# A change to a kernel

A Trainium2 kernel in raw Bass. Each change is traced through the code before it is run; then its result is given, and at the end why.

## The inputs

From the reference program:

~~~python
D_MODEL = 1024
BATCH = 1
SEQ = 512
DEPTH = 1
DEC_BATCH = 1
DEC_SEQ = 64
PAST_LEN = 512
CHUNK = 64
SB_HEAD_DIM = 64
SB_HEADS = D_MODEL // 128
SB_WIDTH = SB_HEADS * SB_HEAD_DIM
SB_QBLOCK = 128
LRU_WIDTH = D_MODEL // 2
LRU_BLOCKS = 8
LRU_BLOCK_DIM = LRU_WIDTH // LRU_BLOCKS
LRU_C = 8.0
CONV_W = 4
SSM_INNER = D_MODEL // 2
SSM_HEAD_DIM = 64
SSM_HEADS = SSM_INNER // SSM_HEAD_DIM
SSM_GROUPS = 2
SSM_HPG = SSM_HEADS // SSM_GROUPS
SSM_STATE = 128
SSM_CONV_DIM = SSM_INNER + 2 * SSM_GROUPS * SSM_STATE
MIX_WIDTH = SB_WIDTH + LRU_WIDTH + SSM_INNER
N_BRANCH = 3
IN_SPLITS = (SB_WIDTH, 2 * SB_WIDTH, 3 * SB_WIDTH,
             3 * SB_WIDTH + LRU_WIDTH, 3 * SB_WIDTH + 2 * LRU_WIDTH,
             3 * SB_WIDTH + 2 * LRU_WIDTH + SSM_INNER,
             3 * SB_WIDTH + 2 * LRU_WIDTH + SSM_INNER + SSM_CONV_DIM)
IN_PROJ_WIDTH = IN_SPLITS[-1] + SSM_HEADS
N_EXPERT_GROUPS = 4
EXPERTS_PER_GROUP = 8
N_EXPERTS = N_EXPERT_GROUPS * EXPERTS_PER_GROUP
~~~

The reference program's inputs, by name, type and shape:

~~~text
x_prompt: float32 [1, 512, 1024]
x_sample: float32 [1, 64, 1024]
cache_sb_k: float32 [1, 1, 512, 8, 64]
cache_sb_v: float32 [1, 1, 512, 8, 64]
state_lru_conv: float32 [1, 1, 3, 512]
state_lru_h: float32 [1, 1, 512]
state_ssm_conv: float32 [1, 1, 3, 1024]
state_ssm_h: float32 [1, 1, 8, 64, 128]
g_mix: float32 [1, 1024]
w_in: float32 [1, 1024, 4104]
w_gate: float32 [1, 1024, 3072]
b_gate: float32 [1, 3072]
w_branch_out: float32 [1, 1536, 1024]
w_out: float32 [1, 1024, 1024]
lru_conv_w: float32 [1, 4, 512]
lru_conv_b: float32 [1, 512]
lru_w_a: float32 [1, 8, 64, 64]
lru_b_a: float32 [1, 512]
lru_w_x: float32 [1, 8, 64, 64]
lru_b_x: float32 [1, 512]
lru_lambda: float32 [1, 512]
ssm_conv_w: float32 [1, 4, 1024]
ssm_conv_b: float32 [1, 1024]
ssm_dt_bias: float32 [1, 8]
ssm_a_log: float32 [1, 8]
ssm_d: float32 [1, 8]
ssm_norm_g: float32 [1, 512]
g_ffn: float32 [1, 1024]
w_router_group: float32 [1, 1024, 4]
b_router_group: float32 [1, 4]
w_router_expert: float32 [1, 1024, 32]
b_router_expert: float32 [1, 32]
w_expert_gate: float32 [1, 32, 1024, 512]
w_expert_up: float32 [1, 32, 1024, 512]
w_expert_down: float32 [1, 32, 512, 1024]
g_final: float32 [1024]
~~~

## The kernel

This version passes the check below. Parts that the changes do not touch are left out, as marked.

~~~python
from contextlib import ExitStack
import concourse.bass as bass
from concourse import mybir
F32 = mybir.dt.float32
F32R = mybir.dt.float32r
I32 = mybir.dt.int32
U32 = mybir.dt.uint32
ALU = mybir.AluOpType
ACT = mybir.ActivationFunctionType
AXX = mybir.AxisListType.X
P = 128
D = 1024
# ... lines 13 to 19 left out
NT = len(TT)
HEADS = 8
HD = 64
PAIRS = HEADS // 2
KB = SEQ // P
W = 512
WT = W // P
STATE = 128
GROUPS = 2
XBC = W + 2 * GROUPS * STATE
XT = XBC // P
CW = 4
GAP = CW - 1
TW = SEQ + GAP + DEC + 1
SAMP = SEQ + GAP
XP = TW + GAP
EPS = 1e-6
NEG = -1.0e30
BIG = 3.0e38
GELU_C = 0.7978845608028654
GELU_A = 0.044715
NG = 4
EPG = 8
NE = NG * EPG
DE = D // 2
BLK = 64
NA = T * 2
OVB = NA // (BLK + 1) + 1
OVB += OVB % 2
EPAIRS = NE // 2
OPAIRS = OVB // 2
NPC = EPAIRS + OPAIRS
PAR_ROWS = [("g_mix", 8), ("b_gate", 24), ("lru_conv_w", 16), ("lru_conv_b", 4), ("ssm_conv_w", 32),
            ("ssm_conv_b", 8), ("lru_b_a", 4), ("lru_b_x", 4), ("lru_lambda", 4), ("ssm_norm_g", 4),
            ("state_lru_h", 4)]
PAR = {}
_n = 0
for _name, _k in PAR_ROWS:
    PAR[_name] = _n
    _n += _k
NPAR = _n
NST = 36
TAILS = 80
SMALL = 1312
ARENA = 53200
ROUND = 12582912.0
DT_RAW, DT_EXP, DT_LOG, DT_END = 2, 3, 4, 6
TOK0 = 1024
UNITS = [("v",)] + [("in", 512 + P * i) for i in range(4)] + [("in", P * i) for i in range(4)]
UNITS += [("in", 3072 + P * i) for i in range(8)]
UNITS += [("in", 1536 + P * i) for i in range(8)] + [("in", 2560 + P * i) for i in range(4)]
GATE0 = len(UNITS)
for _b in range(3):
    for _c in range(KD):
        UNITS += [("gate", _b * D + _c * P)]
        if _c % 2 == 0:
            UNITS += [("branch", _b, _c // 2)]
        if (_b, _c) == (2, 1):
            UNITS += [("out", P * i) for i in range(4)]
OUTU = len(UNITS)
UNITS += [("out", P * i) for i in range(4, 8)]
UIX = {u: i for i, u in enumerate(UNITS)}
NSLOT = 4
ITEMS = [("v", 0, t, 0, 0) for t in range(NT)]
for _c in range(WT):
    ITEMS += [("k", _c, h, 1 + _c, 0) for h in range(2)]
for _c in range(WT):
    ITEMS += [("q", _c, h, 5 + _c, 0) for h in range(2)]
ITEMS += [("dt", 0, h, None, 0) for h in range(2)]
MIX0 = len(ITEMS)
for _c in range(XT):
    ITEMS += [("x", _c, h, 9 + _c, 0) for h in range(2)]
for _c in range(WT):
    ITEMS += [("r", _c, h, 17 + _c, 0) for h in range(2)]
for _c in range(WT):
    ITEMS += [("gb", _c, h, 21 + _c, 0) for h in range(2)]
for _u in range(2):
    ITEMS += [("z", _u, t, 25 + 2 * _u, 0) for t in range(NT)]
MIX1 = len(ITEMS)
for _b in range(3):
    for _c in range(KD):
        for _h in range(2):
# ... lines 102 to 108 stand in the diff
for _i, _it in enumerate(ITEMS):
    IDX[(_it[0],) + _it[1:3] + _it[5:]] = _i
FIRST_OF, LAST_OF = {}, {}
for _i, _it in enumerate(ITEMS):
    for _u in ((_it[3], _it[3] + 1) if _it[0] in "zo" else (_it[3],)):
        FIRST_OF.setdefault(_u, _i)
        LAST_OF[_u] = _i
OUT_EARLY = UIX[("out", 0)]
NVP = 4
NVD = 2
FIRST_SLOT = 2 * NSLOT
SLOT, BEFORE, ARRIVAL = {0: 0, 1: FIRST_SLOT, 2: FIRST_SLOT + 1}, {0: None, 1: None, 2: None}, {0: 1, 1: 1, 2: 1}
_in_slot = [0] * NSLOT
_arrived = [1, 1, 1, 1]
for _u in range(3, len(UNITS)):
    _free = [-1 if w is None else LAST_OF[w] for w in _in_slot]
    if OUT_EARLY <= _u < OUT_EARLY + 4:
        SLOT[_u], BEFORE[_u], ARRIVAL[_u] = NSLOT + _u - OUT_EARLY, None, 4
        continue
    if _u in (25, 27, OUTU, OUTU + 2):
        _s = min((0, 2), key=lambda s: max(_free[s], _free[s + 1]))
    elif _u in (26, 28, OUTU + 1, OUTU + 3):
        _s = SLOT[_u - 1] + 1
    else:
        _s = min(range(NSLOT), key=lambda s: _free[s])
    BEFORE[_u] = _in_slot[_s]
    SLOT[_u] = _s
    _in_slot[_s] = _u
    _arrived[_s] += 1
    ARRIVAL[_u] = _arrived[_s]
AHEAD = 3
SPLIT_AT = {u: FIRST_OF[u] - AHEAD for u, v in enumerate(UNITS) if u > 0 and (v[0] != "branch" or v[1] > 0)}
for _i in range(4):
    SPLIT_AT[OUT_EARLY + _i] = OUT0 - 20 + 4 * _i
    SPLIT_AT[OUTU + _i] = OUT0 + 1 + _i // 2
SPLITS = sorted(SPLIT_AT, key=lambda u: (SPLIT_AT[u], u))
SPLIT_NO = {u: NVP + n for n, u in enumerate(SPLITS)}
DRAINED = []
_cnt = [0, 0]
for _it in ITEMS:
    _e = 1 if _it[0] in DVE_KINDS else 0
    _cnt[_e] += 1
    DRAINED.append((_e, _cnt[_e]))
ATT = [("p", hp, kb) for hp in range(PAIRS) for kb in reversed(range(KB))]
ATT += [("d", 0, kb) for kb in reversed(range(PAST // P + 1))]
NATT = len(ATT)
def att_at(u):
    return (7 * u) // 4
JOBS = {}
def job(item, *what):
    JOBS.setdefault(item, []).append((what[0], what[1:]))
for _u in SPLITS:
    job(SPLIT_AT[_u], "split", _u)
for _t in range(2, NT):
    job(_t - 1, "x_turn", _t)
    job(_t - 1, "u_split", _t)
    if _t + 1 < NT:
        job(_t - 1, "x_norm", _t + 1)
job(NT, "params", 0)
for _i in range(4):
    job(IDX[("k", 0, 0)] + 3 + _i, "past_keys", _i)
for _i in range(NT):
    job(IDX[("q", 0, 0)] + 2 + _i, "keys_out", _i)
job(MIX0 + 1, "dt_turn", 0)
for _s in range(MIX1 - MIX0):
    for _u in range(NATT):
        if att_at(_u) + 3 == _s:
            job(MIX0 + _s, "att_values", _u)
    for _u in range(NATT):
        if att_at(_u) + 2 == _s:
            job(MIX0 + _s, "att_after", _u)
    for _u in range(NATT):
        if att_at(_u) == _s:
            job(MIX0 + _s, "att_scores", _u)
for _c in range(XT):
    job(IDX[("x", _c, 1)] + 1, "conv", _c)
for _c in range(WT):
    job(IDX[("r", _c, 1)] + 1, "conv", XT + _c)
for _u in range(NATT):
    job(MIX0 + att_at(_u), "att_soft", _u)
def mix3(s):
    return MIX1 + 2 * s
job(mix3(1), "state_in", 0)
for _i in range(XT):
    job(mix3(_i // 4), "silu", _i)
for _t in range(NT):
    job(mix3(2 + _t // 2), "ssm_turn", _t)
LRU0, SSD0 = 4, 22
for _c in range(WT):
    job(MIX1 + LRU0 + 4 * _c, "lru", _c)
    job(MIX1 + LRU0 + 4 * _c + 2, "lru_scan", _c)
for _c in range(NT):
    _s = MIX1 + SSD0 + 8 * _c
    job(_s, "ssd_decay", _c)
    job(_s + 2, "ssd_exp", _c)
    job(_s + 3, "ssd_mix", _c)
    job(_s + 5, "ssd_norm", _c)
    job(_s + 8, "ssd_turn", _c)
for _i, _s in enumerate((26, 28)):
    job(MIX1 + _s, "mix_split", 1, _i)
for _t, _s in enumerate((34, 40, 48, 56, 63)):
    job(MIX1 + _s, "mix_split", 2, _t)
for _c in range(KD):
    for _h in range(2):
        job(min(IDX[("b", _c, _h, 2)] + 2, OUT0), "merged_split", _c, _h)
job(MIX1 + SSD0 + 4, "tails_turn", 0)
# ... lines 215 to 221 stand in the diff
    job(_s + _l, "logits", _t)
    if _t < NT - 2:
        job(_s + 4, "pick_group", _t)
        job(_s + 5, "pick_first", _t)
        job(_s + 6, "pick_second", _t)
        job(_s + 7, "ranks", _t)
        job(_s + 7, "place_tile", _t)
    else:
        job(_s + 2, "pick_group", _t)
        job(_s + 3, "pick_first", _t)
_e = OUT0 + 4 * NT
for _w in (("pick_second", NT - 2), ("ranks", NT - 2), ("ffn_norm", NT - 1), ("place_tile", NT - 2), ("hots", 0, NT - 1),
           ("ffn_turn", NT - 1), ("logits", NT - 1), ("table", 0, NT - 1), ("pick_group", NT - 1),
           ("pick_first", NT - 1), ("pick_second", NT - 1), ("ranks", NT - 1), ("place_tile", NT - 1),
           ("hots", NT - 1, NT), ("table", NT - 1, NT), ("slots", 0), ("weights", 0)):
    job(_e, *_w)
NBANK = 4
NMIX = 2 + NT
NITEM = len(ITEMS)
for _i, _j in [(k, v) for k, v in JOBS.items() if k > NITEM]:
    JOBS.setdefault(NITEM, []).extend(_j)
    del JOBS[_i]
def trunk_and_experts(nc, a, o):
    ctx = ExitStack()
    with ctx:
        def sb(name, shape, dt=F32):
            return ctx.enter_context(nc.sbuf_tensor(name, shape, dt))
        def ps(name, shape):
            return ctx.enter_context(nc.psum_tensor(name, shape, F32))
        def sem(name):
            return ctx.enter_context(nc.semaphore(name))
        arena_at = -(-nc.sbuf_base // 32) * 32
        arena = sb("arena", [P, ARENA])
        cut = [0]
        def take(n):
            cut[0] += n
            assert cut[0] <= ARENA, cut[0]
            return cut[0] - n
        def at(off, *dims):
            n = 1
            for d in dims:
                n *= d
            v = arena[:, off:off + n]
            if len(dims) == 2:
                v = v.rearrange("p (a b) -> p a b", a=dims[0])
            if len(dims) == 3:
                v = v.rearrange("p (a b c) -> p a b c", a=dims[0], b=dims[1])
            return v
        def region(name, off, n, dt=F32R):
            return nc.alloc_sbuf_tensor_at(name, [P, n], dt, offset=arena_at + 4 * off)[:, :]
        ident, u_incl, u_strict, neg_l, neg_ones, ones, att_mask, ssd_mask = (
            at(take(P), P) for _ in range(8))
        cpar = at(take(NPAR), NPAR)
        cst = at(take(NST), NST)
        rowc = at(take(60), 60)
        tails = at(take(TAILS), TAILS)
        small = take(SMALL)
        gains_mix = region("gains_mix", take(KD), KD, F32)
        w_dt_off = take(KD * 8)
        w_dt = at(w_dt_off, KD, 8)
        h_off = take(NT * D)
        h = at(h_off, NT, D)
        merged_off = take(KD * T)
        ring_off = take(NSLOT * 2048)
        ring = region("ring", ring_off, NSLOT * 2048, F32)
        ring4 = [at(ring_off + 2048 * s, WT, 256) for s in range(NSLOT)]
        raw = [ring[:, 2048 * s:2048 * s + 1024].rearrange("p (k n) -> p k n", k=KD) for s in range(NSLOT)]
        raw4 = [ring[:, 2048 * s:2048 * s + 1024].rearrange("p (k n) -> p k n", k=WT) for s in range(NSLOT)]
        ring_flat = region("ring_r", ring_off, NSLOT * 2048)
        ring_r = ring_flat.rearrange("p (s k n) -> p s k n", s=2 * NSLOT, k=KD)
        ring_r4 = ring_flat.rearrange("p (s k n) -> p s k n", s=2 * NSLOT, k=WT)
        rest_r = [ring_r[:, 2 * s] for s in range(NSLOT)]
        high_r = [ring_r[:, 2 * s + 1] for s in range(NSLOT)]
        v_raw = ring[:, 0:4096].rearrange("p (k n) -> p k n", k=KD)
        v_rest = ring_flat[:, 0:4096].rearrange("p (k n) -> p k n", k=KD)
        v_high = ring_flat[:, 4096:8192].rearrange("p (k n) -> p k n", k=KD)
        front = cut[0]
        early_off = front + 2 * KD * T + WT * T
        early = region("early", early_off, NSLOT * 2048, F32)
        early_r = region("early_r", early_off, NSLOT * 2048).rearrange("p (s k n) -> p s k n", s=2 * NSLOT, k=KD)
# ... lines 302 to 494 left out
        ms = ps("ms", [P, 512])
# ... lines 496 to 500 left out
        names = """
# ... lines 502 to 507 left out
            tl_ps tl_r gm_r gains_in u2_r u2t_ps u2t_r lg_ps lg_r ids_r fexp_in fexp_r idx_r idx_seen over_c xg_in
            xt2_ps xt2_a xt2_d wu_in wd_in wl_in gate_done up_done gate_th gate_mul hid_r hidt_ps hidt_r down_a
            down_b yh_r yl_r hot_r sc_ps sc_r over_ps over_r fin_r fin_out dve_c pool_c sp_dve sp_act lru_pool side_dma""".split()
        S = {n: sem(n) for n in names}
# ... lines 512 to 651 left out
        def _(pe):
# ... lines 653 to 677 left out
            def item(n):
                it = ITEMS[n]
# ... lines 680 to 703 left out
                elif kind == "o":
                    o0, rows_n = TT[c]
                    if n == OUT0 + 1:
                        pe.wait_ge(S["mix_rest"], NMIX + 2 * KD)
                    out = bank[0:rows_n, 0:256].rearrange("p (a b) -> p a b", a=2)
                    for k in range(KD):
                        if n == OUT0:
# ... lines 711 to 868 left out
                for g in range(2):
                    for hh in range(2):
                        m = pe.matmul(zz[g][:, hh, 0:TW // 2], lru_w[:, g, c, :],
                                      xc[:, c, hh * (TW // 2):(hh + 1) * (TW // 2)], start=True, stop=True)
                m.then_inc(S["lru_ps"], 1)
            def ssd_decay(c):
                o0, n = TT[c]
                pe.wait_ge(S["td_r"], c + 1)
                if c == 0:
                    pe.wait_ge(S["lru_tr"], 2 * WT)
                else:
                    pe.wait_ge(S["m_r"], c)
                    pe.wait_ge(S["ea_r"], c)
                td = at(td_flat, HEADS, n)
                if n == P:
                    for b in range(2):
                        pe.matmul(za[:, b, :], ones[0:n, :], td[0:n, b * 4:(b + 1) * 4, :], start=True, stop=True)
                else:
                    pe.matmul(za[:, 0, :], ones[0:n, :], td[0:n, :, :], start=True, stop=True)
                pe.matmul(zb[0:n, 0, 256:264], u_incl[0:n, 0:n], dA[0:n, c, :], start=True, stop=True)
                lo, _ = tw_cols(c)
                for g in range(GROUPS):
                    m = pe.matmul(zb[0:n, 0, g * n:(g + 1) * n], xconv[:, 4 + g, lo:lo + n],
                                  xconv[:, 6 + g, lo:lo + n], start=True, stop=True)
                m.then_inc(S["dec_ps"], 1)
            def ssd_mix(c):
                o0, n = TT[c]
                lo, _ = tw_cols(c)
                pe.wait_ge(S["m_r"], c + 1)
                pe.wait_ge(S["xdd_r"], c + 1)
                if c == 0:
                    pe.wait_ge(S["turn_r"], 2 * NT)
                else:
                    pe.wait_ge(S["h_r"], c)
                    pe.wait_ge(S["oc_r"], c)
                    if c == NT - 1:
                        pe.wait_ge(S["so_r"], 1)
                m_sb = at(m_flat, HEADS, n)
                for hd in range(HEADS):
                    pe.matmul(zb[0:n, 1, hd * HD:(hd + 1) * HD], m_sb[0:n, hd, :], xdt[0:n, hd, :],
                              start=True, stop=True)
                if c > 0:
                    state = hT if c < NT - 1 else hS
                    for g in range(GROUPS):
                        pe.matmul(oa[0:n, g * 256:(g + 1) * 256], xconv[:, 6 + g, lo:lo + n],
                                  state[:, g * 256:(g + 1) * 256], start=True, stop=True)
                for g in range(GROUPS):
                    m = pe.matmul(ms[:, g * 256:(g + 1) * 256], b_tok[0:n, c, g * P:(g + 1) * P],
                                  xdd[0:n, 4 * g:4 * g + 4, :], start=True, stop=True)
                m.then_inc(S["mix_ps"], 1)
            def ssd_turn(c):
                o0, n = TT[c]
                pe.wait_ge(S["yn_r"], c + 1)
                if c == 0:
                    pe.wait_ge(S["tl_r"], 1)
                for j in range(WT):
                    m = pe.transpose(oa[:, j * P:j * P + n], y_sb[0:n, j * P:(j + 1) * P], ident[0:n, 0:n])
                m.then_inc(S["yt_ps"], 1)
            def tails_turn(_):
                pe.wait_ge(S["lru_h"], 2 * WT)
                pe.wait_ge(S["turn_r"], 2 * NT)
                pe.transpose(oa[0:TAILS, 0:P], tails, ident).then_inc(S["tl_ps"], 1)
            def state_out(i):
                pe.wait_ge(S["h_r"], NT - 1 + i)
                state = [hT, hS][i]
                for j in range(WT):
                    m = pe.transpose(ms[:, j * P:(j + 1) * P], state[:, j * P:(j + 1) * P], ident)
                m.then_inc(S["so_ps"], 1)
            def ffn_turn(t):
                o0, n = TT[t]
                z = zz[t % 2]
                pe.wait_ge(S["u2_r"], t + 1)
                if t >= 2:
                    pe.wait_ge(S["u2t_r"], t - 1)
                for k in range(KD):
                    m = pe.transpose(z[:, k // 4, (k % 4) * P:(k % 4) * P + n], u2[t % 2][0:n, k * P:(k + 1) * P],
                                     ident[0:n, 0:n])
                m.then_inc(S["u2t_ps"], 1)
            def logits(t):
                o0, n = TT[t]
# ... lines 949 to 954 stand in the diff
                                  start=k == 0, stop=k == KD - 1)
                m.then_inc(S["lg_ps"], 1)
            def scatter_last(parts):
                i = EPAIRS - 1
                for k in parts:
                    q, t = divmod(k, NT)
                    o0, n = TT[t]
                    if k == 0:
                        pe.wait_ge(S["hot_r"], i + 1)
                        pe.wait_ge(S["sc_r"], 2 * NT * i)
                    pe.wait_ge(S["yl_r"], 2 * i + q + 1)
                    if k >= NT:
                        pe.wait_ge(S["sc_r"], 2 * NT * i + k - NT + 1)
                    bank = last_bank(k)
                    half = slice(q * 512, (q + 1) * 512)
                    pe.matmul(bank[0:n, :], slot_hot[:, o0:o0 + n], y_high[:, half], start=True, stop=False)
                    pe.matmul(bank[0:n, :], slot_hot[:, o0:o0 + n], y_rest[:, half], start=False, stop=True
                              ).then_inc(S["sc_ps"], 1)
            def scatter(i, parts, behind=True):
                for k in parts:
                    q, t = divmod(k, NT)
                    o0, n = TT[t]
                    if k == 0:
                        pe.wait_ge(S["hot_r"], i + 1)
                        if behind:
                            pe.wait_ge(S["sc_r"], 2 * NT * i)
                    if k == 3:
                        pe.wait_ge(S["yl_r"], 2 * i + 2)
                    pe.wait_ge(S["yl_r"], 2 * i + q + 1)
                    if k >= NBANK:
                        pe.wait_ge(S["sc_r"], 2 * NT * i + k - NBANK + 1)
                    bank = add_bank(k)
                    half = slice(q * 512, (q + 1) * 512)
                    pe.matmul(bank[0:n, :], slot_hot[:, o0:o0 + n], y_high[:, half], start=True, stop=False)
                    pe.matmul(bank[0:n, :], slot_hot[:, o0:o0 + n], y_rest[:, half], start=False, stop=True
                              ).then_inc(S["sc_ps"], 1)
            def scatter_over(j):
                for k in range(2 * NT):
                    t, q = divmod(k, 2)
                    o0, n = TT[t]
                    if k == 0:
                        pe.wait_ge(S["hot_r"], EPAIRS + j + 1)
                    pe.wait_ge(S["yl_r"], 2 * (EPAIRS + j) + q + 1)
                    if k < 2:
                        pe.wait_ge(S["sc_r"], 2 * NT * (EPAIRS - 1) + NT)
                    else:
                        pe.wait_ge(S["over_r"], 2 * NT * j + k - 1)
                    half = slice(q * 512, (q + 1) * 512)
                    pe.matmul(pj[0:n, q, :], over_hot[:, o0:o0 + n], over_high[:, half], start=True, stop=False)
                    pe.matmul(pj[0:n, q, :], over_hot[:, o0:o0 + n], over_rest[:, half], start=False, stop=True
                              ).then_inc(S["over_ps"], 1)
                pe.wait_ge(S["over_r"], 2 * NT * (j + 1))
            def turn_rows(i, spare):
                pe.wait_ge(S["xg_in"], (i + 1) * 16)
                for k in range(KD):
                    z = oa if k < KD // 2 else ms
                    m = pe.transpose(z[:, (k % 4) * P:(k % 4 + 1) * P],
                                     xg.rearrange("s (p k) -> s k p", k=KD)[:, k, :], ident)
                m.then_inc(S["xt2_ps"], 1)
            def into(i, b, w, spare, done):
                for k in range(KD):
                    for j in range(2):
                        m = pe.matmul(za[j * BLK:(j + 1) * BLK, b, :], xT[spare][:, k, j * BLK:(j + 1) * BLK],
                                      w[:, j * KD + k, :], start=k == 0, stop=k == KD - 1)
                m.then_inc(S[done], 1)
            def gate(i, turn, spare):
                par, n_turn = turn
                pe.wait_ge(S["xt2_a"], i + 1)
                pe.wait_ge(S["xt2_d"], i + 1)
                pe.wait_ge(wg_in[par], (n_turn + 1) * 32)
                into(i, 0, w_g[par], spare, "gate_done")
            def down(i, q, ks, w):
                for k in ks:
                    for j in range(2):
                        m = pe.matmul(zb[j * BLK:(j + 1) * BLK, q, :], hidT[:, k, j * BLK:(j + 1) * BLK],
                                      w[:, j * (DE // P) + k, q * 512:(q + 1) * 512],
                                      start=k == 0, stop=k == DE // P - 1)
                if ks[-1] == DE // P - 1:
                    m.then_inc(S[("down_a", "down_b")[q]], 1)
            def expert_pair(i, spare, ahead=None, behind=2, over=None, last=False):
# ... lines 1035 to 1136 left out
        def _(act):
# ... lines 1138 to 1180 left out
            def item(n):
                it = ITEMS[n]
# ... lines 1183 to 1479 left out
        def _(dve):
# ... lines 1481 to 1542 left out
            def item(n):
                it = ITEMS[n]
# ... lines 1545 to 1789 left out
            def pick_group(t):
# ... lines 1791 to 1802 left out
                dve.tensor_tensor(lg[0:n, t, :], ms[0:n, t * 36:(t + 1) * 36], rowc[0:n, 24:60], ALU.add
                                  ).then_inc(S["lg_r"], 1)
                dve.wait_ge(S["lg_r"], t + 1)
# ... lines 1806 to 2059 left out
        def _(pool):
# ... lines 2061 to 2223 left out
            def item(n):
                it = ITEMS[n]
# ... lines 2226 to 2305 left out
~~~

## The check

Each version is built for the chip and then run in the instruction-level simulator with its race detector on. The run must end, and the outputs must be finite and agree with the reference within bounds. A version can fail by a data race, a semaphore race, a deadlock, NaN or inf, wrong values, a read of memory that it has not written, or a refusal by the build. The simulator fills memory that was never written with NaN and refuses most reads of bytes that still belong to an earlier tile.

## Change 1, to the kernel above

~~~diff
--- before.py
+++ after.py
@@ -102,7 +102,8 @@
             ITEMS += [("g", _c, _h, UIX[("gate", _b * D + _c * P)], 0, _b),
                       ("b", _c, _h, UIX[("branch", _b, _c // 2)], _c % 2, _b)]
 OUT0 = len(ITEMS)
-for _t in range(NT):
+ITEMS += [("o", t, q, UIX[("out", 256 * q)], 0) for qs in ((0, 1), (2, 3)) for t in range(2) for q in qs]
+for _t in range(2, NT):
     ITEMS += [("o", _t, q, UIX[("out", 256 * q)], 0) for q in range(4)]
 DVE_KINDS = ("k", "b", "o")
 IDX = {}
@@ -215,7 +216,7 @@
 job(MIX1 + SSD0 + 8 * 3 + 7, "state_out", 0)
 job(MIX1 + SSD0 + 8 * 4 + 7, "state_out", 1)
 for _t in range(NT - 1):
-    _s = OUT0 + 4 * (_t + 1)
+    _s = OUT0 + (4 * (_t + 1) if _t > 0 else 6)
     job(_s, "ffn_norm", _t)
     job(_s + 2, "ffn_turn", _t)
     _l = 3 if _t < NT - 2 else 2
@@ -949,6 +950,8 @@
                 if t == 0:
                     pe.wait_ge(S["side_dma"], 32)
                     pe.wait_ge(S["so_r"], 2)
+                if t == 1:
+                    pe.wait_ge(S["lg_r"], 1)
                 pe.wait_ge(S["u2t_r"], t + 1)
                 for k in range(KD):
                     m = pe.matmul(ms[0:n, t * 36:(t + 1) * 36], u2T[t % 2][:, k, 0:n], w_r[:, k, :],
~~~

### Trace

1. Hunks, in order.
   - Hunk 1 reorders the first eight "o" items. Positions OUT0+0..7 become (t,q) = (0,0),(0,1),(1,0),(1,1),(0,2),(0,3),(1,2),(1,3). Later tiles keep their order. IDX, FIRST_OF, LAST_OF, DRAINED and the projection banks follow from it.
   - Hunk 2 moves tile 0's `_s` from OUT0+4 to OUT0+6, and with it ffn_norm, ffn_turn, logits, the pick jobs, ranks and place_tile.
   - Hunk 3 makes PE wait for lg_r at 1 before logits(1), which writes PSUM tensor `ms`.

2. Weights for the reordered items. q uses units `UIX[("out", 256 * q)]` and the next one. q=2 and q=3 use OUTU..OUTU+3, first needed at OUT0+4 and OUT0+5 instead of OUT0+2 and OUT0+3. Their splits stay at `OUT0 + 1 + _i // 2`, so at OUT0+1 and OUT0+2, which is earlier than the need. LAST_OF of every out unit is still in tile 4, so SLOT, BEFORE and ARRIVAL come out the same. FIRST_OF is computed from the new list. SPLIT_AT overrides the out units, so SPLIT_NO is unchanged.

3. Can a special case by position now hit the wrong item? `n == OUT0` still means (0,0), and `n == OUT0 + 1` still means (0,1). The latter waits `mix_rest` at NMIX + 2*KD, the full count, so item OUT0+2, now tile 1, follows it on the PE queue. Reading tile 1 of the merged data two places sooner is covered by that wait.

4. Is row tile 0 complete when ffn_norm(0) is scheduled? Its last quarter is (0,3) at OUT0+5, and the job is at OUT0+6. Before, it was OUT0+3 and OUT0+4. Tile 1 ends at OUT0+7 and its job is at OUT0+8, as before. The distance is the same. The wait inside ffn_norm is in omitted lines. A fixed count of four drains there would be wrong for tile 0, while a lookup by IDX and DRAINED would be right. The printed lines do not decide this.

5. Job times by hand.
   - Tile 0: norm 6, turn 8, logits 9, group 10, first 11, second 12, ranks and place 13.
   - Tile 1: norm 8, turn 10, logits 11, group 12, first 13, second 14, ranks and place 15.
   - Tile 2: norm 12, turn 14, logits 15, group 16, first 17, second 18, ranks 19.
   - Tile 3: norm 16, turn and logits 18, group 18, first 19.

6. Does PE writing logits(1) meet DVE reading logits(0)? Both touch `ms`, which is [P, 512] fp32 and so one 2 KiB bank. The Trainium skill's PSUM page says a TensorE write and a VectorE read in one bank and quadrant collide even at different columns. The gap shrank from group(0) at 8 and logits(1) at 11 to 10 and 11. Hunk 3 covers it: the read `dve.tensor_tensor(lg[0:n, t, :], ms[0:n, ...` carries `.then_inc(S["lg_r"], 1)`, and PE waits for that value before the first matmul of logits(1). An increment attached to the engine instruction fires on completion, so the read is over.

7. Can that wait hang? PE at 11 needs DVE's group(0) at 10. The printed part of group(0) reads logits(0), issued by PE at 9. DVE's drains up to position 10 need PE items up to 10, all ahead of logits(1). At 10 the list holds pick_group(0) first and ffn_turn(1) second, because tile 0's jobs are appended first. No printed dependency points back to PE's position 11. lg_r is waited on as a lower bound and DVE raises it in tile order, so value 1 can only be tile 0.

8. logits(2) at 15 after group(1) at 12, and logits(3) at 18 after group(2) at 16, keep their positions. u2T alternates by `t % 2`; ffn_turn(2) still waits `u2t_r` at 1 before reusing zz[0]. logits(0) still waits so_r at 2, so the state transposes have left `ms`.

9. New interleaving: group(1) at 12 now precedes ranks(0) at 13, where formerly all of tile 0 finished first. Could shared routing scratch be overwritten? The routing bodies are mostly omitted. The unchanged schedule has the same pattern for tiles 2 and 3: second(2) then group(3) at 18, ranks(2) and place(2) then first(3) at 19. Tiles 0 and 1 have the same parities, and logits(1) before ranks(0) mirrors logits(3) before ranks(2). This shows the order is supported for such a pair, though the scratch lines themselves are unseen.

10. Weighing. No printed line gives a fault. The riskiest new access is logits(1) writing `ms` close to DVE's read of logits(0), closed by `pe.wait_ge(S["lg_r"], 1)`. What remains is the unseen wait in ffn_norm(0); if it counted drains by position, a data race on `h` would come first. The forecast is a pass.

Verdict before the run: it passes the check (chance of passing: 70 in 100).

### Result

The version passed the check. It also gave the right result on a Trainium2 chip.

## Why change 1 passed

A near version failed with a data race:

~~~text
PsumBankConflict: PSUM bank conflict (core 0): PE WRITE(ms) and the earlier DVE READ(ms) both use PSUM bank 7, partitions 0-31, and nothing orders them: the earlier instruction is DVE instruction #511 and engine PE is only synchronized with DVE instructions through #502.
Prior Instruction I-9694 : DVE TensorTensor wait:S[lg_ps]>=1 out=[dt.float32@arena_set+50312:[[53200, 128], [1, 36]]] in=[dt.float32@ms_set:[[512, 128], [1, 36]], dt.float32@arena_set+1196:[[53200, 128], [1, 36]]] op=AluOpType.add  update:S[lg_r]++1
[cut]
~~~

From that version to this one:

~~~diff
--- before.py
+++ after.py
@@ -951,4 +951,6 @@
                     pe.wait_ge(S["side_dma"], 32)
                     pe.wait_ge(S["so_r"], 2)
+                if t == 1:
+                    pe.wait_ge(S["lg_r"], 1)
                 pe.wait_ge(S["u2t_r"], t + 1)
                 for k in range(KD):
~~~

It could most easily have broken in PSUM tensor `ms`, shape `[P, 512]` in fp32, which fills one bank. `logits(0)` and `logits(1)` write different columns of it, and DVE's `pick_group(0)` reads the first 36. Moving `_s` for tile 0 to `OUT0 + 6` puts that read at position 10 and `logits(1)` at 11; before, they stood at 8 and 11.

The deciding rule is in the skill page on PSUM and in the message: two engines must not touch one bank and quadrant unordered, even at different columns. `pe.wait_ge(S["lg_r"], 1)` gives the order, because the increment sits on the reading `tensor_tensor`.

The near version lacks only that wait. Its message names I-9694, DVE #511, reading `ms` with `[1, 36]` and `update:S[lg_r]++1`, while PE is synchronized only through #502. The PE write is likely `logits(1)`; the printed part does not identify it further. In the earlier passing kernel, what ordered the pair at the wider gap was probably a wait in left-out lines.

The trace in hindsight. The forecast was right. Step 6 decided it: bank, read and increment are the ones the near version's message shows, and the new wait is the only line its diff adds. Recounting step 5 gives the same positions, and step 7's list order at position 10 also holds. Step 4 rested on left-out lines (the wait inside `ffn_norm`), and step 9 on unseen routing bodies, closed by likeness to tiles 2 and 3; step 8 closed `logits(2)` and `logits(3)` by unchanged positions, not by a printed wait. The pass settles these doubts for this schedule in the simulator, and the chip run gave the right result.

To carry over. When a reschedule brings a PE write nearer to another engine's read of the same PSUM bank, check that an explicit wait orders the two, even if their columns differ.
